# A change to a kernel

A Trainium2 kernel in raw Bass. Each change is traced through the code before it is run; then its result is given, and at the end why.

## The inputs

From the reference program:

~~~python
D_MODEL = 2048
BATCH = 1
SEQ = 512
DEPTH = 1
HEAD_DIM = 128
HEADS_PER_GROUP = 4
DILATED_GROUPS = ((128, 1), (512, 4), (2048, 16))
N_ATTN_HEADS = HEADS_PER_GROUP * len(DILATED_GROUPS)
ATTN_WIDTH = N_ATTN_HEADS * HEAD_DIM
ATTN_OUT_WIDTH = HEADS_PER_GROUP * HEAD_DIM
ATTN_BLOCK = 128
ROPE_THETA = 10000.0
CONV_CHANNELS = D_MODEL // 2
CONV_WIDTH = 31
N_BRANCHES = 2
IN_SPLITS = [ATTN_WIDTH, 2 * ATTN_WIDTH, 3 * ATTN_WIDTH, 3 * ATTN_WIDTH + 2 * CONV_CHANNELS]
IN_COLS = 3 * ATTN_WIDTH + 2 * CONV_CHANNELS + N_BRANCHES * D_MODEL
PEER_HEADS = 8
PEER_N_KEYS = 128
PEER_N_EXPERTS = PEER_N_KEYS * PEER_N_KEYS
PEER_QUERY_DIM = 256
PEER_HALF = PEER_QUERY_DIM // 2
PEER_TOPK = 16
PEER_CHUNK = 128
NORM_EPS = 1e-6
MASK_VALUE = -1e30
kernel_name = 'hybrid_dilated_conformer_peer_block'
_drawn_inputs = setup_inputs
def setup_inputs(seed: int = 0) -> dict:
    key = jax.random.key(seed)
    ks = jax.random.split(key, 20)
    f32 = jnp.float32
    D = D_MODEL
    nrm = lambda k, shape, scale: jax.random.normal(k, shape, f32) * scale
    return {
        'x': nrm(ks[0], (BATCH, SEQ, D), 1.0),
        'c': nrm(ks[1], (BATCH, D), 1.0),
        'positions': (jnp.arange(SEQ, dtype=jnp.int32)[None, :]
                      + jax.random.randint(ks[2], (BATCH, 1), 0, 4096, dtype=jnp.int32)),
        'ada_w': nrm(ks[3], (DEPTH, D, 6 * D), 0.5 * D ** -0.5),
        'ada_b': nrm(ks[4], (DEPTH, 6 * D), 0.01),
        'norm_gains': 1.0 + nrm(ks[5], (DEPTH, 4, D), 0.05),
        'w_in': nrm(ks[6], (DEPTH, D, IN_COLS), D ** -0.5),
        'w_attn_o': nrm(ks[7], (DEPTH, ATTN_OUT_WIDTH, D), ATTN_OUT_WIDTH ** -0.5),
        'conv_w': nrm(ks[8], (DEPTH, CONV_WIDTH, 1, CONV_CHANNELS), CONV_WIDTH ** -0.5),
        'conv_b': nrm(ks[9], (DEPTH, CONV_CHANNELS), 0.01),
        'conv_ln_g': 1.0 + nrm(ks[10], (DEPTH, CONV_CHANNELS), 0.05),
        'conv_ln_b': nrm(ks[11], (DEPTH, CONV_CHANNELS), 0.01),
        'w_conv_o': nrm(ks[12], (DEPTH, CONV_CHANNELS, D), CONV_CHANNELS ** -0.5),
        'w_out': nrm(ks[13], (DEPTH, D, D), D ** -0.5),
        'peer_w_q': nrm(ks[14], (DEPTH, D, PEER_HEADS * PEER_QUERY_DIM), D ** -0.5),
        'peer_sub_keys': nrm(ks[15], (DEPTH, PEER_HEADS, 2, PEER_N_KEYS, PEER_HALF), PEER_HALF ** -0.5),
        'peer_down': nrm(ks[16], (DEPTH, PEER_N_EXPERTS, D), D ** -0.5),
        'peer_up': nrm(ks[17], (DEPTH, PEER_N_EXPERTS, D), (PEER_HEADS * PEER_TOPK) ** -0.5),
    }
def setup_inputs(seed=0):
    import zlib
    import numpy as np
    out = dict(_drawn_inputs(seed))
    spreads = {}
    factors = {'conv_ln_b': 3.607}
    for name, (base, spread) in spreads.items():
        noise = np.random.default_rng([zlib.crc32(name.encode()), seed]).standard_normal(out[name].shape)
        drawn = base * np.exp(spread * noise) if base else spread * noise
        out[name] = __import__('jax').numpy.asarray(drawn.astype(out[name].dtype))
    for name, factor in factors.items():
        out[name] = (out[name] * factor).astype(out[name].dtype)
    return out
~~~

## The kernel

This version passes the check below. Parts that the changes do not touch are left out, as marked.

~~~python
import concourse.bass as bass
from concourse import mybir
from contextlib import ExitStack
import itertools
D = 2048
S = 512
P = 128
DH = 128
HG = 4
NG = 3
DILATIONS = (1, 4, 16)
AW = NG * HG * DH
CC = D // 2
CW = 31
CO = CC // P
PH = 8
TK = 16
KT = D // P
TT = S // P
NT = 512
EPS = 1e-6
SCALE = float(DH) ** -0.5
MASK = -1e30
# ... lines 24 to 35 stand in the diff
    return (p, 0, 128) if p < 128 + DRAIN else (p - DRAIN, 128, BLOCKS)
C_ID = 0
C_ONE = C_ID + P
C_SEL = C_ONE + P
# ... lines 40 to 48 left out
S_ADAB = S_C + KT
S_GAIN = S_ADAB + 6 * KT
S_CB = S_GAIN + 4 * KT
# ... lines 52 to 56 left out
PI = 3.1415925
PI_C1 = 6.28125
PI_C2 = 0.0019350051879882812
PI_C3 = TWO_PI - PI_C1 - PI_C2
# ... lines 61 to 74 stand in the diff
                v += 4
            else:
                a += 4
    return done, act, dve
# ... lines 79 to 99 stand in the diff
    for b in range(count):
        s = b % few if b < change else (b - change) % more
        table.append((s, fills.get(s, 0), last.get(s)))
        fills[s] = fills.get(s, 0) + 1
        last[s] = b
    return table
D_KB, U_KB = (64, 72, 80, 0, 8), (88, 96, 104, 16, 169)
# ... lines 107 to 113 stand in the diff
        on_dve |= {(5 + 3 * g, 2), (5 + 3 * g, 3), (6 + 3 * g, 0), (6 + 3 * g, 1), (6 + 3 * g, 2)}
    count, n = {}, [0, 0]
    for chunk in itertools.product(range(13), range(4)):
        n[chunk in on_dve] += 1
        count[chunk] = n[chunk in on_dve]
    return on_dve, count
# ... lines 120 to 132 left out
def block_kernel(nc, x, ada_w, w_in, w_attn_o, w_conv_o, w_out, w_q, down, up, keysT, pos, small, const, out):
# ... lines 134 to 141 left out
    with ctx:
# ... lines 143 to 149 left out
        ps = psum[:, :].rearrange("p (b n) -> p b n", b=8)
# ... lines 151 to 186 left out
        cv = u[:, :, 0:S]
# ... lines 188 to 193 left out
        attnT = view(161, HG, S)
# ... lines 195 to 213 left out
        ident = cst[:, C_ID:C_ID + P]
        ones = cst[:, C_ONE:C_ONE + P]
# ... lines 216 to 225 left out
        tring = [view(kb, 4, NT) for kb in T_KB]
        x_row = [view(kb, D) for kb in T_KB]
        hT = view(32, KT, S)
        mixT = view(112, KT, S)
# ... lines 230 to 232 left out
        sqt = view(185, HG, S - P)
        keys = [view(104, KT, P), view(169, KT, P)]
        sc = [view(kb, KT, P) for kb in (169, 144, 152, 160)]
# ... lines 236 to 262 left out
        scr_o = nc.dram_tensor("attn_parts", [NG, S, OW], fp32, kind="Internal").ap()
# ... lines 264 to 274 left out
        w_in_sem = [sem(f"w_in{s}") for s in range(4)]
# ... lines 276 to 319 left out
        t_in = [sem(f"t_in{s}") for s in range(len(T_KB))]
        t_used = sem("t_used")
        g_done = sem("g_done")
        act_took = sem("act_took")
        dve_took = sem("dve_took")
        mix_ready = sem("mix_ready")
        adaT_done = sem("adaT_done")
        modc_ready = sem("modc_ready")
        sqs_used = sem("sqs_used")
        sq2_ready = sem("sq2_ready")
        ss_done = sem("ss_done")
        std2_ready = sem("std2_ready")
        h2n_ready = sem("h2n_ready")
        h2_ready = sem("h2_ready")
        keys_in = sem("keys_in")
        gap2_ready = sem("gap2_ready")
        exp2_ready = sem("exp2_ready")
        routed = sem("routed")
# ... lines 338 to 359 left out
        def _(sp):
            def ada_load(q):
                for i in range(4):
                    for j in range(2):
                        n = 8 * q + 2 * i + j
                        if n >= 4:
                            sp.wait_ge(ada_used, n - 3)
# ... lines 367 to 372 left out
            def early_load(G, half):
                phase = EARLY.index(G)
                j, q = phase // 2, 2 * (phase % 2) + half
                for i in range(4):
                    n = 8 * phase + 4 * half + i
                    if n >= 4:
                        sp.wait_ge(early_used, n - 3)
                    nc.sync.dma_start(early_ada[phase][i], ada_w[i * NT:(i + 1) * NT, (2 + j) * D + q * NT:(2 + j) * D + (q + 1) * NT]
                                      .rearrange("(k p) c -> p k c", p=P)).then_inc(early_in[i], 16)
            def w_load(c0, G):
                for s in range(4):
                    if G - 1 in EARLY and s == 0:
                        if G - 1 == EARLY[1]:
                            sp.wait_ge(glu_ready, 8)
                        if G - 1 > EARLY[1]:
                            heads = HG * ((G - 5) // 3)
                            sp.wait_ge(pv_done, heads)
                            sp.wait_ge(z_ready, heads)
                        early_load(G - 1, 0)
                    if s < 3:
                        sp.wait_ge(w_used, 3 * (G - 1) + s + 1)
                    else:
                        sp.wait_ge(proj_done, 4 * G)
# ... lines 396 to 402 left out
            w_load(GLU0 + CC + NT, 2)
            w_load(GLU0 + NT, 3)
            for g in range(NG):
                for part in range(3):
                    w_load(g * NT + part * AW, 4 + 3 * g + part)
            at = 0
            def put(dst, src):
                nonlocal at
                s, _, prev = T_SLOT[at]
                if prev is not None:
                    whole, value = ENDS[prev]
                    sp.wait_ge(g_done if whole else t_used, value)
                nc.sync.dma_start(dst[s], src).then_inc(t_in[s], 16)
                at += 1
            def rows(w, r0, n, c0):
                put([r[:, 0:n // P, :] for r in tring], w[r0:r0 + n, c0:c0 + NT].rearrange("(k p) c -> p k c", p=P))
            def stores(J):
                sp.wait_ge(out_ready, J + 1)
                r0 = 32 * J
# ... lines 422 to 464 stand in the diff
        @block.gpsimd
        def _(pool):
            def low(G, s):
# ... lines 468 to 480 left out
            for n in range(2 * KT):
                if n >= 4:
                    pool.wait_ge(ada2_used, n - 3)
                j, i = 2 + n // KT, n % KT
                nc.gpsimd.dma_start(ada_ring[n % 4], ada_w[i * P:(i + 1) * P, (2 + j) * D:(3 + j) * D]).then_inc(ada2_in[n % 4], 16)
# ... lines 486 to 491 left out
            pool.wait_ge(ada2_used, 2 * KT)
            for first, last in ((0, 128), (128, BLOCKS)):
                for i in range(first, last + UP_LAG):
                    if i < last:
                        s, _, prev = D_SLOT[i]
                        if i % 128 < 32 and i % 8 == 0:
                            pool.wait_ge(routed, 4 * (i // 128) + i % 128 // 8 + 1)
# ... lines 499 to 505 stand in the diff
                        s, _, prev = U_SLOT[b]
# ... lines 507 to 513 stand in the diff
            def mm(o, a, b, start, stop):
                return nc.tensor.matmul(o, a, b, start=start, stop=stop)
            pe.wait_ge(consts_in, 32)
            def transpose_x(k):
                if k >= 3:
                    pe.wait_ge(h_high, k - 2)
                for t in range(TT):
                    ins = nc.tensor.transpose(ps[:, k % 3, t * P:(t + 1) * P], xt[:, t, k * P:(k + 1) * P], ident)
                ins.then_inc(xT_done, 1)
            def columns(bank, at, sums, count):
                for k in range(count):
                    ins = mm(ps[:, bank, at + k:at + k + 1], sums[:, k * P:(k + 1) * P], ones[:, 0:1], True, True)
                return ins
            def product(o, a_high, a_low, b_high, b_low, start, stop):
                mm(o, a_high, b_high, start, False)
                mm(o, a_high, b_low, False, False)
                return mm(o, a_low, b_high, False, stop)
            def split_ready(G, s):
                pe.wait_ge(w_low_dve if (G, s) in LOW_ON_DVE else w_low_done, LOW_COUNT[G, s])
            def project_chunk(G, half, s):
                split_ready(G, s)
                for m in range(4):
                    cols = slice(m * P, (m + 1) * P)
# ... lines 537 to 589 left out
            for g, dil in enumerate(DILATIONS):
# ... lines 591 to 604 left out
                def scores(h):
                    H = HG * g + h
                    if h >= 2:
                        pe.wait_ge(s_read, H - 1)
                    S_ = psum[:, 1024 * (h % 2):1024 * (h % 2) + 1024].rearrange("p (b k) -> p b k", b=TT)
                    for b in range(TT):
                        qb = q_sb[:, h, b * P:(b + 1) * P]
                        if g == 0:
                            pb = max(b - 1, 0)
                            mm(S_[:, b, 0:P], qb, k_sb[:, h, pb * P:(pb + 1) * P], True, True)
                        ins = mm(S_[:, b, P:2 * P], qb, k_sb[:, h, b * P:(b + 1) * P], True, True)
                    ins.then_inc(s_done, 1)
# ... lines 617 to 666 left out
            def modulation_columns(j):
# ... lines 668 to 671 left out
                pe.wait_ge(ada2_used, KT * (j - 1))
                columns(7, KT * j, acc[j % 2], KT).then_inc(adaT_done, 1)
            def g3_rows():
                pe.wait_ge(modc_ready, 3)
                for kb in range(4):
                    for c in range(4):
                        ins = mm(ps[32 * c:32 * c + 32, 7, kb * P:(kb + 1) * P],
                                 modc[:, 3, 4 * c + kb:4 * c + kb + 1].to_broadcast([P, 32]), ident, True, True)
                ins.then_inc(g3_done, 1)
# ... lines 681 to 692 left out
            def weighted_rows(b):
                s, fills, _ = U_SLOT[b]
                J = b // 32
# ... lines 696 to 703 left out
            def z_sum(J):
                pe.wait_ge(zsq_ready, J + 1)
                pe.wait_ge(h2r_ready, 4 * (J + 1) if J in (3, GROUPS - 1) else 4 * (J + 2))
                mm(ps[:, 7, 0:1], same, zq[:, 0:1], True, True).then_inc(zss_done, 1)
            def x2_rows(J):
                pe.wait_ge(zstd_ready, J + 1)
                for kb in range(4):
                    for c in range(4):
                        ins = mm(ps[32 * c:32 * c + 32, 7, kb * P:(kb + 1) * P],
                                 mixT[:, 4 * c + kb, 32 * J:32 * J + 32], ident, True, True)
                ins.then_inc(x2r_done, 1)
            pos_ = 0
            def retrieve(upto):
                nonlocal pos_
                while pos_ < upto:
                    b, first, last = place(pos_)
                    if b % 32 == 0 and b < last:
                        for i in range(4):
                            h2_quarter(b // 32, i)
                    if first <= b - LAG < last:
                        weighted_rows(b - LAG)
                    J = b // 32 - 1
                    if first <= 32 * J < last and b % 32 == 25:
                        z_sum(J)
                    if first <= 32 * J < last and b % 32 == 27:
                        x2_rows(J)
                    pos_ += 1
            chunk_at = 0
            def chunk_in():
# ... lines 733 to 834 stand in the diff
            st = Steps(act, act_step)
            A = nc.scalar.activation
            nc.scalar.dma_start(sml, small).then_inc(consts_in, 16)
            nc.scalar.dma_start(cst, const).then_inc(consts_in, 16)
            nc.scalar.dma_start(cosT.bitcast(i32), pos[0:1, :].to_broadcast([P, S])).then_inc(pos_in, 16)
# ... lines 840 to 842 left out
            A(csil, sml[:, S_C:S_C + KT], ACT.Silu).then_inc(csil_ready, 1)
# ... lines 844 to 846 left out
            A(std[:, 0:TT], ssq[:, 0:TT], ACT.Sqrt, scale=1.0 / D, bias=eps).then_inc(std_ready, 1)
# ... lines 848 to 882 left out
            for g in range(NG):
# ... lines 884 to 918 left out
                for b in range(TT):
                    rows = scr_o[g, b * P:(b + 1) * P, :] if g == 0 else scr_o[g].rearrange("(l r) c -> r l c", r=TT)[b]
                    nc.scalar.dma_start(rows, o_sb[:, b, :]).then_inc(o_stored, 16)
# ... lines 922 to 934 left out
            for c in range(CO):
                act.wait_ge(ln_centred, c + 1)
                A(sq[:, c, :], cv[:, c, :], ACT.Square).then_inc(ln_sq, 1)
# ... lines 938 to 944 left out
            def attention_turned(t):
                act.wait_ge(attnT_done, t + 1)
                A(attnT[:, :, t * P:(t + 1) * P], ps[:, 4 + t % 2, :].rearrange("p (h d) -> p h d", h=HG), ACT.Copy).then_inc(attnT_ready, 1)
            def gate_exp(t, n):
                act.wait_ge(gap2_ready, 4 * t + n + 1)
                g_ = gate[:, 2 * n:2 * n + 2, :]
                A(g_, g_, ACT.Exp).then_inc(exp2_ready, 1)
            def h2_quarters(J):
                for i in range(4):
# ... lines 954 to 956 left out
                    A(h2r[:, i * NT:(i + 1) * NT], ps[:, 7, :], ACT.Copy).then_inc(h2r_ready, 1)
# ... lines 958 to 972 left out
            def z_std(J):
                act.wait_ge(zss_done, J + 1)
                A(zq[:, 1:2], ps[:, 7, 0:1], ACT.Sqrt, scale=1.0 / D, bias=eps).then_inc(zstd_ready, 1)
            pos_ = 0
            def retrieve(upto):
                nonlocal pos_
                while pos_ < upto:
                    b, first, last = place(pos_)
                    if b % 32 == 0 and b < last:
                        h2_quarters(b // 32)
                    unit = b // 16 - 1
                    if first <= 16 * unit < last:
                        if b % 16 == 3:
                            unit_gelu(unit)
                        if 7 <= b % 16 < 15:
                            block_weights(16 * unit + 2 * (b % 16 - 7))
                            block_weights(16 * unit + 2 * (b % 16 - 7) + 1)
                    J = b // 32 - 1
                    if first <= 32 * J < last and b % 32 == 24:
                        z_squares(J)
# ... lines 993 to 1057 stand in the diff
                            act.wait_ge(g_done, DONE[c, "sc", i - 1] + 4)
                        A(sqt[:, m, 0:n], ps[:, m, 0:n], ACT.Copy).then_inc(act_took, 1)
                    for m in range(4):
                        act.wait_ge(g_done, DONE[c, "sc", i] + m + 1)
# ... lines 1062 to 1076 stand in the diff
            st = Steps(dve, dve_step)
            V = nc.vector
            dve.wait_ge(consts_in, 32)
            dve.wait_ge(pos_in, 16)
# ... lines 1081 to 1131 left out
            def conv_pair(c0, lows, early=None):
                if c0:
                    dve.wait_ge(conv_ready, c0)
                last = {}
                for j in range(1, CW):
                    for c in (c0, c0 + 1):
                        total, tap, src = conv_sum[c - c0], sc_w[:, c, j:j + 1], u[:, c, j:j + S]
# ... lines 1139 to 1191 left out
            def rope(dst, g, h, bank, n):
                dve.wait_ge(proj_done, n)
                dil = DILATIONS[g]
                src = ps[:, bank, :]
# ... lines 1196 to 1241 left out
            for c in range(CO):
                V.scalar_tensor_tensor(cv[:, c, :], ps[:, 7, :], -1.0 / CC, cv[:, c, :], ALU.mult, ALU.add).then_inc(ln_centred, 1)
# ... lines 1244 to 1266 left out
            for c in range(CO):
                V.tensor_tensor(cv[:, c, :], cv[:, c, :], ln_r, ALU.mult).then_inc(ln_norm, 1)
# ... lines 1269 to 1324 left out
            def in_blocks(buf, t, j, s, n):
                at = 32 * j + 8 * n
                return buf[32 * s:32 * s + 32, t % 2, at:at + 8].rearrange("p (h q) -> p h q", h=2)
            def route(t, n, step):
# ... lines 1329 to 1355 left out
                else:
                    for j in range(4):
                        for s in range(4):
                            rows = picked[32 * j:32 * j + 32].rearrange("p h b (q s) -> p h b q s", s=4)
                            ins = V.scalar_tensor_tensor(in_blocks(idx4, t, j, s, n), rows[:, :, 0, :, s], float(P),
                                                         rows[:, :, 1, :, s], ALU.mult, ALU.add)
                    ins.then_inc(routed, 1)
            def gates(t, n):
                dve.wait_ge(exp2_ready, 4 * t + n + 1)
                g_ = gate[:, 2 * n:2 * n + 2, :]
                st.link(V.tensor_reduce(den, g_, AX, ALU.add))
                st.link(V.reciprocal(rden, den))
                for j in range(4):
                    for s in range(4):
                        rows = g_[32 * j:32 * j + 32].rearrange("p h (q s) -> p h q s", s=4)
                        ins = V.tensor_tensor(in_blocks(gate4, t, j, s, n), rows[:, :, :, s],
                                              rden[32 * j:32 * j + 32].unsqueeze(2).to_broadcast([32, 2, 4]), ALU.mult)
                ins.then_inc(gate_ready, 1)
            def dot(b):
                s, fills, _ = D_SLOT[b]
# ... lines 1376 to 1380 left out
            def unit_act(n):
# ... lines 1382 to 1385 left out
                at = 16 * (n % 8)
                V.tensor_tensor(actv[:, n % 2, :], gel[:, n % 2, :], gate4[:, n // 8 % 2, at:at + 16], ALU.mult).then_inc(act_ready, 1)
# ... lines 1388 to 1399 left out
            def retrieve(upto):
                nonlocal pos_
                while pos_ < upto:
                    b, first, last = place(pos_)
                    J = b // 32 - 1
                    if first <= 32 * J < last and b % 32 == 28:
                        finish(J)
                    if b < last:
                        dot(b)
                    unit = b // 16 - 1
# ... lines 1410 to 1416 stand in the diff
                        if step == 20:
# ... lines 1418 to 1442 stand in the diff
                        dve.wait_ge(act_took, ATOOK[c, "gc", cg] + m + 1)
                        dve.wait_ge(g_done, DONE[c, "co", cg] + m + 1)
                        V.tensor_tensor(sgc[:, m, 0:n], sgc[:, m, 0:n], ps[:, m, 0:n], ALU.mult).then_inc(dve_took, 1)
                    for m in range(4):
# ... lines 1447 to 1453 stand in the diff
                            modulation(0)
                            modulation(1)
                        if cg == 2:
# ... lines 1457 to 1464 stand in the diff
                    st.did(V.tensor_tensor(y_, y_, row[:, 0:n].unsqueeze(1).to_broadcast(wide), ALU.mult))
                st.seen(st.n)
                for t in range(n // P):
                    tokens_t = slice(t0 + t * P, t0 + (t + 1) * P)
                    for m in range(4):
                        dve.wait_ge(g_done, DONE[c, "x", t] + m + 1)
                        for k in range(4):
                            ins = V.scalar_tensor_tensor(mixT[:, 4 * m + k, tokens_t], hT[:, 4 * m + k, tokens_t],
# ... lines 1473 to 1495 stand in the diff
    import numpy as np
    c = np.zeros((P, C_END), np.float32)
    c[:, C_ID:C_ID + P] = np.eye(P)
# ... lines 1499 to 1515 left out
def kernel(x, c, positions, ada_w, ada_b, norm_gains, w_in, w_attn_o, conv_w, conv_b, conv_ln_g, conv_ln_b,
           w_conv_o, w_out, peer_w_q, peer_sub_keys, peer_down, peer_up):
# ... lines 1518 to 1526 left out
    keysT = np.asarray(peer_sub_keys).reshape(2 * PH, P, P).transpose(2, 0, 1).reshape(P, 2 * PH * P)
    ins = {
        "x": np.asarray(x)[0], "ada_w": np.asarray(ada_w)[0], "w_in": np.asarray(w_in)[0],
        "w_attn_o": np.asarray(w_attn_o)[0], "w_conv_o": np.asarray(w_conv_o)[0], "w_out": np.asarray(w_out)[0],
        "w_q": np.asarray(peer_w_q)[0], "down": np.asarray(peer_down)[0], "up": np.asarray(peer_up)[0],
        "keysT": keysT, "pos": np.asarray(positions), "small": small, "const": constants(),
    }
    nc = bacc.Bacc("TRN2", target_bir_lowering=False, num_devices=1)
    arrays, args = {}, []
    for name, a in ins.items():
        arrays[f"in_{name}"] = np.ascontiguousarray(a)
        args.append(nc.dram_tensor(f"in_{name}", a.shape, mybir.dt.from_np(a.dtype), kind="ExternalInput").ap())
# ... lines 1539 to 1542 left out
~~~

## The check

Each version is built for the chip and then run in the instruction-level simulator with its race detector on. The run must end, and the outputs must be finite and agree with the reference within bounds. A version can fail by a data race, a semaphore race, a deadlock, NaN or inf, wrong values, a read of memory that it has not written, or a refusal by the build. The simulator fills memory that was never written with NaN and refuses most reads of bytes that still belong to an earlier tile.

## Change 1, to the kernel above

~~~diff
--- before.py
+++ after.py
@@ -24,12 +24,14 @@
 LOWEST = -3.4028235e38
 GLU0 = 3 * AW
 GATE0 = GLU0 + 2 * CC
-TAIL = ((0, P), (P, S - P))
+STAGES = (("mix", 0, P), ("rest", 0, P), ("mix", P, S - P), ("rest", P, P), ("rest", 2 * P, S - 2 * P))
+NTH = [sum(k == kind for k, _, _ in STAGES[:c]) for c, (kind, _, _) in enumerate(STAGES)]
+FIRST = 2
 GROUPS = TT * 4
 BLOCKS = GROUPS * 32
 LAG = 24
 UP_LAG = 22
-WIDE = 160
+WIDE = 208
 DRAIN = 32
 END = BLOCKS + DRAIN + 64
 def place(p):
@@ -61,14 +63,17 @@
 ROUND = 12582912.0
 def mix_at(k):
     return 12 - 4 * (k // 4) + k % 4
+def tail_groups(c):
+    stage, t0, n = STAGES[c]
+    if stage == "mix":
+        return [(kind, cg, k) for cg in range(4) for kind, k in (("ga", 4), ("gc", 4), ("ao", 2), ("co", 2))]
+    return ([("out", i, 4) for i in range(4)] + [("x", t, 1) for t in range(n // P)]
+            + [(kind, i, k) for i in range(4) for kind, k in (("q", 4), ("sc", 0))])
 def tail_counts():
     done, act, dve = {}, {}, {}
     d = a = v = 0
-    for c, (t0, n) in enumerate(TAIL):
-        groups = [(kind, cg) for cg in range(4) for kind in ("ga", "gc", "ao", "co")]
-        groups += [("out", i) for i in range(4)] + [("x", t) for t in range(n // P)]
-        groups += [(kind, i) for i in range(4) for kind in ("q", "sc")]
-        for kind, i in groups:
+    for c in range(len(STAGES)):
+        for kind, i, _ in tail_groups(c):
             done[c, kind, i], act[c, kind, i], dve[c, kind, i] = d, a, v
             d += 4
             if kind in ("ao", "co", "x"):
@@ -79,21 +84,29 @@
 DONE, ATOOK, VTOOK = tail_counts()
 def chunk_ends():
     out, plain = [], 0
-    for c, (t0, n) in enumerate(TAIL):
-        groups = [(kind, cg, k) for cg in range(4) for kind, k in (("ga", 4), ("gc", 4), ("ao", 2), ("co", 2))]
-        groups += [("out", i, 4) for i in range(4)] + [("x", t, 1) for t in range(n // P)] + [("q", i, 4) for i in range(4)]
-        for kind, i, k in groups:
+    for c in range(len(STAGES)):
+        for kind, i, k in tail_groups(c):
             for _ in range(k - 1):
                 plain += 1
                 out.append((False, plain))
-            out.append((True, DONE[c, kind, i] + 4))
+            if k:
+                out.append((True, DONE[c, kind, i] + 4))
     return out
 ENDS = chunk_ends()
+LAST = len(STAGES) - 1
+TAIL_END = DONE[LAST, "sc", 3] + 4
 def tail_chunks(c):
-    return 4 * 12 + 16 + TAIL[c][1] // P + 16
+    return sum(k for _, _, k in tail_groups(c))
+ALONE = sum(tail_chunks(c) for c in range(FIRST))
 def block_pace():
-    last = 48 + 16 + TAIL[1][1] // P + 4
-    return [min((i + 1) * (128 + DRAIN) // last, 128 + DRAIN) for i in range(tail_chunks(1))]
+    out = [(i + 1) * 106 // 48 for i in range(48)]
+    out += [106 + (i + 1) * (128 + DRAIN - 106) // 17 for i in range(17)]
+    out += [128 + DRAIN + 8 * i for i in range(4) for _ in range(4)]
+    out += [128 + DRAIN + 24 + 3 * (i + 1) // 2 for i in range(tail_chunks(LAST))]
+    assert len(out) == len(ENDS) - ALONE
+    return out
+def reached(chunks):
+    return PACE[chunks - 1 - ALONE] if chunks > ALONE else 0
 PACE = block_pace()
 def slot_table(count, change, few, more):
     table, fills, last = [], {}, {}
@@ -107,7 +120,7 @@
 D_SLOT = slot_table(BLOCKS, WIDE, 3, len(D_KB))
 U_SLOT = slot_table(BLOCKS, WIDE, 3, len(U_KB))
 T_KB = (0, 8, 16, 24, 96)
-T_SLOT = slot_table(tail_chunks(0) + tail_chunks(1), tail_chunks(0), len(T_KB), 3)
+T_SLOT = slot_table(len(ENDS), ALONE, len(T_KB), 3)
 def low_counts():
     on_dve = {(2, 2), (2, 3), (3, 0), (3, 1)}
     for g in range(NG):
@@ -422,43 +435,43 @@
                 for c in range(4):
                     nc.sync.dma_start(out[r0:r0 + 32, c * NT:(c + 1) * NT], zs[32 * c:32 * c + 32, :]).then_inc(out_stored, 16)
             stored = 0
-            def behind(c):
+            def behind():
                 nonlocal stored
-                if c == 1:
-                    i = at - tail_chunks(0) - 7
-                    while i >= 0 and 32 * stored + 62 <= PACE[i]:
-                        stores(stored)
-                        stored += 1
+                while 32 * stored + 62 + (DRAIN if stored > 3 else 0) <= reached(at - 7):
+                    stores(stored)
+                    stored += 1
             sp.wait_ge(proj_done, 52)
             nc.sync.dma_start(keys[0].rearrange("p k c -> p (k c)"), keysT).then_inc(keys_in, 16)
-            for c, (t0, n) in enumerate(TAIL):
-                for cg in range(4):
-                    for s in range(4):
-                        rows(w_in, s * NT, NT, GATE0 + cg * NT)
-                        behind(c)
-                    for s in range(4):
-                        rows(w_in, s * NT, NT, GATE0 + D + cg * NT)
-                        behind(c)
-                    for s in range(2):
-                        rows(w_attn_o, s * 2 * P, 2 * P, cg * NT)
-                        behind(c)
-                    for s in range(2):
-                        rows(w_conv_o, s * NT, NT, cg * NT)
-                        behind(c)
-                if c == 1:
-                    sp.wait_ge(routed, 4)
-                    nc.sync.dma_start(keys[1].rearrange("p k c -> p (k c)"), keysT).then_inc(keys_in, 16)
-                for i in range(4):
-                    for s in range(4):
-                        rows(w_out, s * NT, NT, i * NT)
-                        behind(c)
-                for t in range(t0 // P, (t0 + n) // P):
-                    put(x_row, x[t * P:(t + 1) * P, :])
-                    behind(c)
-                for i in range(4):
-                    for s in range(4):
-                        rows(w_q, s * NT, NT, i * NT)
-                        behind(c)
+            for c, (kind, t0, n) in enumerate(STAGES):
+                if kind == "mix":
+                    for cg in range(4):
+                        for s in range(4):
+                            rows(w_in, s * NT, NT, GATE0 + cg * NT)
+                            behind()
+                        for s in range(4):
+                            rows(w_in, s * NT, NT, GATE0 + D + cg * NT)
+                            behind()
+                        for s in range(2):
+                            rows(w_attn_o, s * 2 * P, 2 * P, cg * NT)
+                            behind()
+                        for s in range(2):
+                            rows(w_conv_o, s * NT, NT, cg * NT)
+                            behind()
+                else:
+                    if NTH[c] == 1:
+                        sp.wait_ge(routed, 4)
+                        nc.sync.dma_start(keys[1].rearrange("p k c -> p (k c)"), keysT).then_inc(keys_in, 16)
+                    for i in range(4):
+                        for s in range(4):
+                            rows(w_out, s * NT, NT, i * NT)
+                            behind()
+                    for t in range(t0 // P, (t0 + n) // P):
+                        put(x_row, x[t * P:(t + 1) * P, :])
+                        behind()
+                    for i in range(4):
+                        for s in range(4):
+                            rows(w_q, s * NT, NT, i * NT)
+                            behind()
             for J in range(stored, GROUPS):
                 stores(J)
             sp.wait_ge(out_stored, 64 * GROUPS)
@@ -499,7 +512,7 @@
                         if prev is not None:
                             pool.wait_ge(dots_done, prev + 1)
                         if i == WIDE:
-                            pool.wait_ge(g_done, DONE[1, "sc", 3] + 4)
+                            pool.wait_ge(g_done, TAIL_END)
                         gather(down, d_row[s], i, d_in[s])
                     b = i - UP_LAG
                     if b >= first:
@@ -507,7 +520,7 @@
                         if prev is not None:
                             pool.wait_ge(u_used, prev + 1)
                         if b == WIDE:
-                            pool.wait_ge(g_done, DONE[1, "sc", 3] + 4)
+                            pool.wait_ge(g_done, TAIL_END)
                         gather(up, u_row[s], b, u_in[s])
         @block.tensor
         def _(pe):
@@ -733,102 +746,108 @@
                 s, fills, _ = T_SLOT[chunk_at]
                 pe.wait_ge(t_in[s], 16 * (fills + 1))
                 return s
-            def chunk_out(c):
+            def chunk_out():
                 nonlocal chunk_at
                 chunk_at += 1
-                if c == 1:
-                    retrieve(PACE[chunk_at - 1 - tail_chunks(0)])
-            def tail(c):
-                t0, n = TAIL[c]
-                tok = slice(t0, t0 + n)
-                def group(chunks, per, src, place, free, base, between=None):
-                    for s in range(chunks):
-                        r = tring[chunk_in()]
-                        for m in range(4):
-                            if s == 0 and free is not None:
-                                pe.wait_ge(free, base + m + 1)
-                            for k in range(per):
-                                ins = mm(ps[:, m, 0:n], r[:, k, m * P:(m + 1) * P], src[:, place(per * s + k), tok],
-                                         s == 0 and k == 0, s == chunks - 1 and k == per - 1)
-                            if s == chunks - 1:
-                                ins.then_inc(g_done, 1)
-                        if s < chunks - 1:
-                            ins.then_inc(t_used, 1)
-                        if s == 0 and between is not None:
-                            between()
-                        chunk_out(c)
-                def plain(k):
-                    return k
-                def squares(buf, count, first, last):
-                    for i in range(count):
-                        ins = mm(ps[:, 6, 0:n], ones, buf[:, i, 0:n], first and i == 0, last and i == count - 1)
-                    return ins
+                retrieve(reached(chunk_at))
+            def group(chunks, per, src, place, t0, n, free, base, between=None):
+                for s in range(chunks):
+                    r = tring[chunk_in()]
+                    for m in range(4):
+                        if s == 0 and free is not None:
+                            pe.wait_ge(free, base + m + 1)
+                        for k in range(per):
+                            ins = mm(ps[:, m, 0:n], r[:, k, m * P:(m + 1) * P], src[:, place(per * s + k), t0:t0 + n],
+                                     s == 0 and k == 0, s == chunks - 1 and k == per - 1)
+                        if s == chunks - 1:
+                            ins.then_inc(g_done, 1)
+                    if s < chunks - 1:
+                        ins.then_inc(t_used, 1)
+                    if s == 0 and between is not None:
+                        between()
+                    chunk_out()
+            def plain(k):
+                return k
+            def mix(c):
+                _, t0, n = STAGES[c]
                 for cg in range(4):
                     if cg:
-                        group(4, 4, hT, plain, dve_took, VTOOK[c, "co", cg - 1])
+                        group(4, 4, hT, plain, t0, n, dve_took, VTOOK[c, "co", cg - 1])
                     elif c == 0:
                         pe.wait_ge(h_joined, 1)
-                        group(4, 4, hT, plain, None, 0)
+                        group(4, 4, hT, plain, t0, n, None, 0)
                         ln_squares()
                     else:
                         pe.wait_ge(h_joined, 4)
-                        group(4, 4, hT, plain, act_took, ATOOK[0, "sc", 3])
-                    group(4, 4, hT, plain, act_took, ATOOK[c, "ga", cg])
+                        group(4, 4, hT, plain, t0, n, act_took, ATOOK[c - 1, "sc", 3])
+                    group(4, 4, hT, plain, t0, n, act_took, ATOOK[c, "ga", cg])
                     if c == 0 and cg == 0:
                         attention_turned(0)
                     if cg == 0:
                         pe.wait_ge(attnT_ready, 1 if c == 0 else TT)
-                    group(2, 2, attnT, plain, act_took, ATOOK[c, "gc", cg])
+                    group(2, 2, attnT, plain, t0, n, act_took, ATOOK[c, "gc", cg])
                     if cg == 0:
                         pe.wait_ge(convT_ready, CO)
-                    group(2, 4, cv, plain, dve_took, VTOOK[c, "ao", cg])
+                    group(2, 4, cv, plain, t0, n, dve_took, VTOOK[c, "ao", cg])
                     if c == 0 and cg == 0:
                         for t in range(1, TT):
                             attention_turned(t)
                     if c == 0 and cg == 2:
                         modulation_columns(2)
+            def rest(c):
+                (_, t0, n), r = STAGES[c], NTH[c]
+                def squares(buf, count, first, last):
+                    for i in range(count):
+                        ins = mm(ps[:, 6, 0:n], ones, buf[:, i, 0:n], first and i == 0, last and i == count - 1)
+                    return ins
                 for i in range(4):
                     def before():
                         if i:
                             pe.wait_ge(act_took, ATOOK[c, "out", i])
                             squares(sqt, 4, i == 1, False).then_inc(sqs_used, 1)
-                    if i == 0:
-                        pe.wait_ge(mix_ready, 16 * (c + 1))
-                        group(4, 4, mixT, mix_at, dve_took, VTOOK[c, "co", 3], before)
+                    if i == 0 and STAGES[c - 1][0] == "mix":
+                        pe.wait_ge(mix_ready, 16 * (NTH[c - 1] + 1))
+                        group(4, 4, mixT, mix_at, t0, n, dve_took, VTOOK[c - 1, "co", 3], before)
+                    elif i == 0:
+                        group(4, 4, mixT, mix_at, t0, n, act_took, ATOOK[c - 1, "sc", 3], before)
                     else:
-                        group(4, 4, mixT, mix_at, act_took, ATOOK[c, "out", i - 1], before)
-                    if c == 0 and i == 0:
+                        group(4, 4, mixT, mix_at, t0, n, act_took, ATOOK[c, "out", i - 1], before)
+                    if r == 0 and i == 0:
                         modulation_columns(3)
                 pe.wait_ge(act_took, ATOOK[c, "out", 3] + 4)
                 squares(sqt, 4, False, True).then_inc(ss_done, 1)
-                for t in range(t0 // P, (t0 + n) // P):
-                    r = x_row[chunk_in()]
+                for t in range(n // P):
+                    x_t = x_row[chunk_in()]
                     for m in range(4):
-                        if t > t0 // P:
-                            pe.wait_ge(dve_took, VTOOK[c, "x", t - t0 // P - 1] + m + 1)
+                        if t:
+                            pe.wait_ge(dve_took, VTOOK[c, "x", t - 1] + m + 1)
                         for k in range(4):
-                            ins = nc.tensor.transpose(ps[:, m, k * P:(k + 1) * P], r[:, (4 * m + k) * P:(4 * m + k + 1) * P], ident)
+                            ins = nc.tensor.transpose(ps[:, m, k * P:(k + 1) * P], x_t[:, (4 * m + k) * P:(4 * m + k + 1) * P], ident)
                         ins.then_inc(g_done, 1)
-                    chunk_out(c)
+                    chunk_out()
                 for kk in range(8):
-                    pe.wait_ge(sq2_ready, 8 * c + kk + 1)
+                    pe.wait_ge(sq2_ready, 8 * r + kk + 1)
                     ins = squares(sqt[:, 2 * (kk % 2):2 * (kk % 2) + 2, :], 2, kk == 0, kk == 7)
                     ins.then_inc(sqs_used if kk < 7 else ss_done, 1)
-                pe.wait_ge(h2_ready, KT * (c + 1))
-                pe.wait_ge(keys_in, 16 * (c + 1))
+                pe.wait_ge(h2_ready, KT * (r + 1))
+                pe.wait_ge(keys_in, 16 if r == 0 else 32)
                 for i in range(4):
                     if i == 0:
-                        group(4, 4, hT, plain, dve_took, VTOOK[c, "x", n // P - 1])
+                        group(4, 4, hT, plain, t0, n, dve_took, VTOOK[c, "x", n // P - 1])
                     else:
-                        group(4, 4, hT, plain, act_took, ATOOK[c, "sc", i - 1])
+                        group(4, 4, hT, plain, t0, n, act_took, ATOOK[c, "sc", i - 1])
                     for m in range(4):
                         pe.wait_ge(act_took, ATOOK[c, "q", i] + m + 1)
                         for t in range(n // P):
-                            ins = mm(ps[:, m, t * P:(t + 1) * P], sqt[:, m, t * P:(t + 1) * P], keys[c][:, 4 * i + m, :], True, True)
+                            ins = mm(ps[:, m, t * P:(t + 1) * P], sqt[:, m, t * P:(t + 1) * P], keys[min(r, 1)][:, 4 * i + m, :], True, True)
                         ins.then_inc(g_done, 1)
-            tail(0)
-            g3_rows()
-            tail(1)
+            for c, (kind, _, _) in enumerate(STAGES):
+                if c == FIRST:
+                    g3_rows()
+                if kind == "mix":
+                    mix(c)
+                else:
+                    rest(c)
             retrieve(END)
         @block.scalar
         def _(act):
@@ -993,65 +1012,65 @@
                     if first <= 32 * J < last and b % 32 == 26:
                         z_std(J)
                     t, n = b // 128 + 1, (b % 128 - 44) // 24
-                    if first and t < TT and b % 128 >= 44 and (b % 128 - 44) % 24 == 0 and n < 4:
+                    if t == TT - 1 and b % 128 >= 44 and (b % 128 - 44) % 24 == 0 and n < 4:
                         gate_exp(t, n)
                     pos_ += 1
             chunk_at = 0
-            def passed(c, chunks):
+            def passed(chunks):
                 nonlocal chunk_at
                 chunk_at += chunks
-                if c == 1:
-                    retrieve(PACE[chunk_at - 1 - tail_chunks(0)])
-            def tail(c):
-                t0, n = TAIL[c]
+                retrieve(reached(chunk_at))
+            def mix(c):
+                _, t0, n = STAGES[c]
                 tok = slice(t0, t0 + n)
                 for cg in range(4):
-                    passed(c, 3)
+                    passed(3)
                     for m in range(4):
                         act.wait_ge(g_done, DONE[c, "ga", cg] + m + 1)
                         A(mixT[:, mix_at(4 * cg + m), tok], ps[:, m, 0:n], ACT.Sigmoid).then_inc(act_took, 1)
                     if c == 0 and cg == 0:
                         conv_activation()
-                    if c == 1 and cg == 0:
-                        gate_exp(0, 3)
-                    passed(c, 4)
+                    passed(4)
                     for m in range(4):
                         act.wait_ge(g_done, DONE[c, "gc", cg] + m + 1)
                         if c or cg:
-                            act.wait_ge(mix_ready, 16 * c + 4 * cg)
+                            act.wait_ge(mix_ready, 16 * NTH[c] + 4 * cg)
                         elif m == 0:
                             act.wait_ge(lnsq_done, 1)
                         A(sgc[:, m, 0:n], ps[:, m, 0:n], ACT.Sigmoid).then_inc(act_took, 1)
                     if c == 0 and cg == 0:
                         for t in range(TT):
                             attention_turned(t)
-                    passed(c, 5)
+                    passed(5)
+            def rest(c):
+                (_, t0, n), r = STAGES[c], NTH[c]
+                tok = slice(t0, t0 + n)
                 for i in range(4):
-                    passed(c, 3)
+                    passed(3)
                     for m in range(4):
                         act.wait_ge(g_done, DONE[c, "out", i] + m + 1)
                         A(hT[:, 4 * i + m, tok], ps[:, m, 0:n], ACT.Copy)
-                        if i == 0 and m == 0:
-                            act.wait_ge(mix_ready, 16 * (c + 1))
+                        if i == 0 and m == 0 and STAGES[c - 1][0] == "mix":
+                            act.wait_ge(mix_ready, 16 * (NTH[c - 1] + 1))
                         if i and m == 0:
-                            act.wait_ge(sqs_used, 10 * c + i)
+                            act.wait_ge(sqs_used, 10 * r + i)
                         A(sqt[:, m, 0:n], ps[:, m, 0:n], ACT.Square).then_inc(act_took, 1)
-                    passed(c, 1)
-                act.wait_ge(ss_done, 2 * c + 1)
+                    passed(1)
+                act.wait_ge(ss_done, 2 * r + 1)
                 A(row[:, 0:n], ps[:, 6, 0:n], ACT.Sqrt, scale=1.0 / D, bias=eps).then_inc(std2_ready, 1)
-                passed(c, n // P)
+                passed(n // P)
                 act.wait_ge(dve_took, VTOOK[c, "x", n // P - 1] + 4)
                 for kk in range(8):
                     if kk >= 2:
-                        act.wait_ge(sqs_used, 10 * c + 3 + kk - 1)
+                        act.wait_ge(sqs_used, 10 * r + 3 + kk - 1)
                     A(sqt[:, 2 * (kk % 2):2 * (kk % 2) + 2, 0:n], mixT[:, 2 * kk:2 * kk + 2, tok], ACT.Square).then_inc(sq2_ready, 1)
-                act.wait_ge(ss_done, 2 * c + 2)
+                act.wait_ge(ss_done, 2 * r + 2)
                 A(row[:, 0:n], ps[:, 6, 0:n], ACT.Sqrt, scale=1.0 / D, bias=eps).then_inc(std2_ready, 1)
                 for k in range(KT):
-                    act.wait_ge(h2n_ready, 4 * c + k // 4 + 1)
+                    act.wait_ge(h2n_ready, 4 * r + k // 4 + 1)
                     A(hT[:, k, tok], hT[:, k, tok], ACT.Identity, scale=modc[:, 2, k:k + 1], bias=modc[:, 1, k:k + 1]).then_inc(h2_ready, 1)
                 for i in range(4):
-                    passed(c, 3)
+                    passed(3)
                     for m in range(4):
                         act.wait_ge(g_done, DONE[c, "q", i] + m + 1)
                         if m == 0 and i:
@@ -1062,15 +1081,18 @@
                         for t in range(t0 // P, (t0 + n) // P):
                             ins = A(sc[t][:, 4 * i + m, :], ps[:, m, t * P - t0:(t + 1) * P - t0], ACT.Copy)
                         ins.then_inc(act_took, 1)
-                    passed(c, 1)
+                    passed(1)
                     if i:
-                        gate_exp(c, i - 1)
-                if c == 0:
+                        gate_exp(r, i - 1)
+                gate_exp(r, 3)
+            for c, (kind, _, _) in enumerate(STAGES):
+                if c == FIRST:
                     act.wait_ge(g3_done, 1)
                     A(g3r, ps[:, 7, :], ACT.Copy).then_inc(g3_ready, 1)
-            tail(0)
-            tail(1)
-            gate_exp(1, 3)
+                if kind == "mix":
+                    mix(c)
+                else:
+                    rest(c)
             retrieve(END)
         @block.vector
         def _(dve):
@@ -1410,7 +1432,7 @@
                     if b % 16 == 5 and first <= 16 * unit < last:
                         unit_act(unit)
                     t, n = b // 128 + 1, (b % 128 - 28) // 24
-                    if first and t < TT and b % 128 >= 28 and n < 4:
+                    if t == TT - 1 and b % 128 >= 28 and n < 4:
                         step = (b % 128 - 28) % 24
                         if step % 2 == 0 and step < 12:
                             route(t, n, step // 2)
@@ -1418,25 +1440,23 @@
                             gates(t, n)
                     pos_ += 1
             chunk_at = 0
-            def passed(c, chunks):
+            def passed(chunks):
                 nonlocal chunk_at
                 chunk_at += chunks
-                if c == 1:
-                    retrieve(PACE[chunk_at - 1 - tail_chunks(0)])
-            def tail(c):
-                t0, n = TAIL[c]
+                retrieve(reached(chunk_at))
+            def mix(c):
+                _, t0, n = STAGES[c]
                 tok = slice(t0, t0 + n)
-                wide = [P, 4, n]
                 for cg in range(4):
                     if c == 0:
                         condition(2 + cg // 2, 8 * (cg % 2), 8 * (cg % 2) + 5)
-                    passed(c, 9)
+                    passed(9)
                     for m in range(4):
                         dve.wait_ge(act_took, ATOOK[c, "ga", cg] + m + 1)
                         dve.wait_ge(g_done, DONE[c, "ao", cg] + m + 1)
                         mixed = mixT[:, mix_at(4 * cg + m), tok]
                         V.tensor_tensor(mixed, mixed, ps[:, m, 0:n], ALU.mult).then_inc(dve_took, 1)
-                    passed(c, 2)
+                    passed(2)
                     if c == 0:
                         condition(2 + cg // 2, 8 * (cg % 2) + 5, 8 * (cg % 2) + 6)
                     for m in range(4):
@@ -1447,7 +1467,7 @@
                         dve.wait_ge(dve_took, VTOOK[c, "co", cg] + m + 1)
                         mixed = mixT[:, mix_at(4 * cg + m), tok]
                         V.tensor_tensor(mixed, mixed, sgc[:, m, 0:n], ALU.add).then_inc(mix_ready, 1)
-                    passed(c, 1)
+                    passed(1)
                     if c == 0:
                         condition(2 + cg // 2, 8 * (cg % 2) + 6, 8 * (cg % 2) + 8)
                         if cg == 0:
@@ -1457,8 +1477,12 @@
                             modulation(2)
                 if c == 0:
                     modulation(3)
-                passed(c, 16)
-                dve.wait_ge(std2_ready, 2 * c + 1)
+            def rest(c):
+                (_, t0, n), r = STAGES[c], NTH[c]
+                tok = slice(t0, t0 + n)
+                wide = [P, 4, n]
+                passed(16)
+                dve.wait_ge(std2_ready, 2 * r + 1)
                 st.link(V.reciprocal(row[:, 0:n], row[:, 0:n]))
                 for i in range(4):
                     y_ = hT[:, 4 * i:4 * i + 4, tok]
@@ -1473,23 +1497,26 @@
                                                          modc[:, 0, 4 * m + k:4 * m + k + 1], ps[:, m, k * P:(k + 1) * P],
                                                          ALU.mult, ALU.add)
                         ins.then_inc(dve_took, 1)
-                    passed(c, 1)
-                dve.wait_ge(std2_ready, 2 * c + 2)
+                    passed(1)
+                dve.wait_ge(std2_ready, 2 * r + 2)
                 dve.wait_ge(dve_took, VTOOK[c, "x", n // P - 1] + 4)
                 st.link(V.reciprocal(row[:, 0:n], row[:, 0:n]))
                 for i in range(4):
                     V.tensor_tensor(hT[:, 4 * i:4 * i + 4, tok], mixT[:, 4 * i:4 * i + 4, tok],
                                     row[:, 0:n].unsqueeze(1).to_broadcast(wide), ALU.mult).then_inc(h2n_ready, 1)
                 for i in range(4):
-                    passed(c, 4)
+                    passed(4)
                     dve.wait_ge(act_took, ATOOK[c, "sc", i] + 4)
                     for step in range(6):
-                        route(c, i, step)
+                        route(r, i, step)
                     if i:
-                        gates(c, i - 1)
-                gates(c, 3)
-            tail(0)
-            tail(1)
+                        gates(r, i - 1)
+                gates(r, 3)
+            for c, (kind, _, _) in enumerate(STAGES):
+                if kind == "mix":
+                    mix(c)
+                else:
+                    rest(c)
             retrieve(END)
 _OUT = ((1, S, D), "float32")
 def constants():
~~~

### Trace

1. Diff in order.
- `TAIL` becomes `STAGES`: mix 0..127, rest 0..127, mix 128..511, rest 128..255, rest 256..511. `NTH` = 0,0,1,1,2. `WIDE` goes 160 to 208.
- `tail_groups`, `tail_counts`, `chunk_ends`: the bookkeeping behind `DONE`, `ATOOK`, `VTOOK`, `ENDS`.
- `block_pace`, `reached`: how far each engine interleaves blocks per weight chunk.
- `T_SLOT`: ring split at `ALONE`.
- SP: `behind()`, stage loop, `keys[1]` loaded once.
- Pool: `TAIL_END` waits at `WIDE`.
- PE, ACT, DVE: `tail` splits into `mix` and `rest`; banks 0-3 and 6, `sqt`, `hT`, `row`, `sc`. Tile 2 routing moves from `retrieve` into the last `rest`.

2. Counts. Stage chunks are 48, 33, 48, 33, 34 = 196, and `ALONE` = 81. `block_pace` yields 48+17+16+34 = 115 = 196-81, so the assert holds. `sc` has k=0: `range(-1)` is empty and `if k` skips it, so `ENDS` has 196 entries. PE adds 4 to `g_done` for each group, `sc` and `x` included, matching `d += 4`.

3. Semaphore bases in `rest`. `sqs_used` rises 3 times in `before` and 7 times for kk<7, giving 10 per rest; ACT waits use 10*r. `ss_done` and `std2_ready` rise twice, `sq2_ready` 8 times, `h2n_ready` 4 and `h2_ready` 16; all bases use r. `mix_ready` after stage 2 is 32 = 16*(NTH[2]+1).

4. Is bank 0-3 or `sqt` reuse between stages 3 and 4 open? PE's first group of stage 4 waits `ATOOK[3, "sc", 3] + m + 1`. ACT wrote those copies only after `DONE[3, "sc", 3] + m + 1`, so PE's reads of `sqt` are finished before ACT squares into it. Bank 6 is covered by `h2_ready`, which follows ACT's second Sqrt.

5. `keys[1]` at 169 KB overlays `sc[0]`. SP waits `routed >= 4`, which ends tile 0's routing. `keys_in` reaches 32 once and `keys[min(r, 1)]` serves r=1 and r=2. The upstream user of 169 KB, U slot 4, comes only at b >= 208 behind `TAIL_END`.

6. Could pool's `TAIL_END` wait at block 208 block the tail? The highest pace is 184 + 3*34//2 = 235. Position 234 is b = 202. Down gathers run to 207 and up gathers to 185, while PE needs only up to 178. The tail needs nothing past the wait.

7. Stage 3 `q` groups: paces are 160, 168, 176, 184, the same for all four chunks of a group. DVE's `passed(4)` for i=1 does blocks 128..135, which need `routed` 5; `route(1, 0)` preceded it. For i=3 it does 144..151, needing 7; also issued before. `unit_act(8)` at b=149 uses gates n=0,1, issued by then; its own waits are in omitted lines.

8. ACT in stage 3, group 3: `passed(3)` already reaches 184, so blocks up to 151 are done before the `sc` waits. PE takes the same positions after the group's first chunk. At the fourth chunk no position is left, so ACT's pause on `sc` holds nothing PE wants.

9. Now stage 4, where the pace rises inside groups: `128 + DRAIN + 24 + 3 * (i + 1) // 2`, base 184. The out chunks are indices 0..15, x 16..17, and q group 0 is 18..21. Index 20 gives 184 + 63//2 = 215; index 21 gives 184 + 66//2 = 217. So the group's fourth chunk carries positions 215 and 216.

10. ACT at q group 0 of stage 4: its count is 16 + 2 + 3 = 21 chunks, so `passed(3)` calls `retrieve(215)` and stops after position 214. It then waits for q, copies into `sqt`, and waits `act.wait_ge(g_done, DONE[c, "sc", i] + m + 1)`. Only after that does `passed(1)` take it through positions 215 and 216.

11. PE at the same place: `group` with s == 3 increments `g_done` for q, then calls `chunk_out()`, which runs `retrieve(217)`. The `sc` matmuls are issued only after `group` returns. Position 215 is b=183, with `weighted_rows(159)`. Position 216 is b=184, with `weighted_rows(160)`, since 184 - 24 = 160 >= 128.

12. Who makes the weights of block 160? In ACT's `retrieve`, unit = b//16 - 1, and `block_weights(16 * unit + 2 * (b % 16 - 7))` at b=183 gives unit 10 and blocks 160, 161. That is position 215, which ACT has not run. Block 159 was made at b=182, position 214, so PE passes 215 and stops at 216.

13. The cycle: PE at position 216 needs ACT's position 215. ACT's position 215 stands behind the `sc` wait of group 0. The `sc` increments stand behind PE's position 216. Both streams are in program order, so no timing opens it. The waits inside `weighted_rows` are omitted (696 to 703); the link rests on the `block_weights` name and on LAG = 24 trailing the production by one position.

14. Could the earlier version have had the same cycle? There q group 0's fourth chunk was index 70 of tail 1: 70*160//71 = 157 to 160, positions 157..159 with first = 0 and last = 128. b - LAG = 133..135 is not below 128, so `weighted_rows` was not called. Later q chunks stayed at 160. That hazard was thus absent before.

15. Other places with a fourth chunk: in `out`, `ga` and `gc`, ACT waits only for `g_done` increments made before `chunk_out`, so it moves on and PE's retrieval is fed. The x chunks also wait for DVE, whose retrieval to 208 came earlier. SP's `behind` trails by seven chunks. Only the q/sc pair pauses ACT behind PE's retrieval.

16. Weighing: counts, reuse of `sqt`, `keys` and bank 6, and the block 208 wait close. The pace of the last stage places b=184 in a q group's last chunk, where PE needs weights that ACT can make only after PE's later `sc` matmuls. This is independent of schedule, so the forecast is a hang in stage 4, before the final stores. The remaining doubt is the omitted body of `weighted_rows`.

Verdict before the run: it deadlocks (chance of passing: 17 in 100).

### Result

The version deadlocked.

~~~text
DeadlockException: Deadlock detected!
simulate(): machine quiescent with 13 timeline(s) still parked — deadlock:
  Core 0: PE waits for ACT, ACT waits for PE.
  Core 0: PE is stuck at I-12963 (EventSemaphore, just before kernel.py:528): diag_ready (Sem216) is 160 and must be >= 161. ACT I-17778 (Activation, kernel.py:986) would add 1, but comes 9 instructions after I-17765, where ACT is stuck; 351 more instructions would add to it.
  Core 0: ACT is stuck at I-17765 (Activation, kernel.py:1082): g_done (Sem182) is 260 and must be >= 261. PE I-12970 (Matmult, kernel.py:528) would add 1, but comes 6 instructions after I-12963, where PE is stuck; 27 more instruction
~~~

## Trying a fix

Step 13 found this cycle. PE's `diag_ready` 160 against 161 is its wait for block 160; ACT's `g_done` 260 against 261 is `DONE[4, "sc", 0] + 1`. The message's ACT line is cut. The stage 4 pace must hold still at each `q` group's fourth chunk.

~~~diff
--- before.py
+++ after.py
@@ -103,5 +103,5 @@
     out += [106 + (i + 1) * (128 + DRAIN - 106) // 17 for i in range(17)]
     out += [128 + DRAIN + 8 * i for i in range(4) for _ in range(4)]
-    out += [128 + DRAIN + 24 + 3 * (i + 1) // 2 for i in range(tail_chunks(LAST))]
+    out += [128 + DRAIN + 24 + 3 * (i + (i < 18 or i % 4 != 1)) // 2 for i in range(tail_chunks(LAST))]
     assert len(out) == len(ENDS) - ALONE
     return out
~~~

Indices 21, 25, 29 and 33 now repeat their predecessor's pace: 215, 221, 227, 233. ACT therefore reaches every position PE needs before its `sc` wait, in all four groups. The list keeps 115 rising-or-equal entries, and the held positions move to the next group's first chunk or to `retrieve(END)`. The gathers before block 208 still suffice. What remains is a fault in the stretch after this point, which the deadlock could have hidden. Chance of passing: 82 in 100.

The patched version passed the check.

The run confirms the build and simulation; a chip was not run. The patch cures the cycle and keeps the change, moving some interleaved work of PE, ACT and DVE later, and SP's `stores(4)` by one chunk, since `behind` reads the same table. "must hold still at each `q` group's fourth chunk" is false: posting `g_done` for `sc` before `retrieve` would do, and groups 1 to 3 needed no hold. There PE's last blocks were 166, 172 and 178; ACT had already made 171, 175 and 179. The other waits in `weighted_rows` are not printed.

## Why change 1 failed

The rule comes from the code: each engine's waits and increments sit in one program-order stream, and a pair of crossing waits can close only if each engine stands before the increment the other needs. The earlier kernel was protected by `last`: at the matching chunk no weighted rows were due, and the pace then stayed at 160.

A chip, not run, would hang too: the waits are real semaphore waits, and unsatisfiable waits are what the Trainium skill's "Debugging Trainium Hangs" lists as a cause.

The trace in hindsight. The forecast was right. Steps 9 to 11 and 13 decided it, and the patched version's pass bears the cause out.

Step 12 is false in "Block 159 was made at b=182, position 214": 182 % 16 is 6, which makes nothing. Blocks 158 and 159 come at b=174, position 206. The cycle is unaffected.

Step 15 is false in "ACT waits only for `g_done` increments": `out` also waits `sqs_used` and `mix_ready`, and `gc` waits `mix_ready` or `lnsq_done`. Its "Only the q/sc pair pauses ACT behind PE's retrieval" is false too: PE also posts `ss_done` after its retrieval for the `out` and `x` chunks, but ACT has run the same positions before it waits there.

Step 13's link through the left-out body of `weighted_rows` was a guess from names; the wait on `diag_ready` settles it. Step 7 left `unit_act`'s waits open. The message's `g_done` of 260 shows that those at b=149 were met: PE's q group 0 of stage 4 waits for DVE's `x` work of that stage, which follows `unit_act(8)` in DVE's stream.

To carry over. When a pace table for interleaved work changes, compare at each chunk the position each engine has reached when it blocks. Check especially where one engine advances before posting an increment and its partner advances only after waiting for it.
